# Row gather, cumulative sum along the rows, then a matrix product

A Trainium2 kernel in Tile, and a series of changes to it. Each change is traced through the code, then its result is given.

The kernel handles 256 tiles of 128 gathered rows, two tiles to a group, so 128 groups; GPSIMD issues one indirect DMA per tile into `g32`, and the scalar engine casts a group into one of four `g16` buffers. On the tensor engine `sums` multiplies a tile by the triangular matrix `ut` into PSUM `pa`, the vector engine's `carry` adds the running total and writes fp16 into `cst`, and `project` multiplies `cst` by `w16` into one of two `pb` buffers. The scalar engine's `drain` copies `pb` to `ob`, and the sync queue stores it. All order between engines comes from hand-written semaphores: `s_c` counts group casts, `s_a` sums, `s_d` carries, `s_b` projected groups and `s_e` drains. `Lane.need` emits a wait only when its value is above what that engine has already waited for.

## The reference

~~~python
import numpy as np
def setup_inputs():
    B, S, N, D = (16, 4096, 2048, 512)
    return {'x': np.random.randn(B, S, D).astype(np.float32), 'indices': np.sort(np.stack([np.random.choice(S, N, replace=False) for _ in range(B)]), axis=1).astype(np.int64), 'w': np.random.randn(D, D).astype(np.float32)}
def reference(x, indices, w):
    B, S, D = x.shape
    N = indices.shape[1]
    b_idx = np.arange(B)[:, None]
    gathered = x[b_idx, indices, :].copy()
    cs = np.cumsum(gathered, axis=1)
    return np.matmul(cs, w).astype(np.float32)
import numpy as _np_drawn
_drawn = setup_inputs
def setup_inputs():
    _np_drawn.random.seed(137565180)
    return _drawn()
~~~

## The kernel

This version passes the check below.

~~~python
from contextlib import ExitStack
import concourse.bass as bass
import concourse.tile as tile
from concourse import bass_utils, mybir
from concourse._compat import with_exitstack
P = 128
FP32 = mybir.dt.float32
FP16 = mybir.dt.float16
U32 = mybir.dt.uint32
class Lane:
    def __init__(self, eng):
        self.eng = eng
        self.seen = {}
    def need(self, sem, value):
        if value > 0 and self.seen.get(sem.num, 0) < value:
            self.eng.wait_ge(sem, value)
            self.seen[sem.num] = value
@with_exitstack
def kernel_body(
    ctx: ExitStack,
    tc: tile.TileContext,
    x: bass.AP,
    indices: bass.AP,
    w: bass.AP,
    out: bass.AP,
):
    nc = tc.nc
    B, S, D = x.shape
    N = indices.shape[1]
    R = 2
    Q = P // R
    DC = D // P
    NT = N // P
    T = B * NT
    G = T // R
    GB = NT // R
    KI = T // P
    FIRST = 2 * R
    NG = 16
    NH = 4
    NA = 4
    NB = 2
    NC = 4
    NO = 8
    AH = 2
    assert D == 512 and N % (R * P) == 0 and T % P == 0
    x_flat = x.rearrange("b s d -> (b s) d")
    const = ctx.enter_context(tc.tile_pool(name="const", bufs=1))
    ps = ctx.enter_context(tc.tile_pool(name="ps", bufs=1, space=bass.MemoryType.PSUM))
    idx_first = const.tile([P, FIRST, 2], U32)
    idx64 = const.tile([P, KI, 2 * P], U32)
    idxf = const.tile([P, KI, P], FP32)
    idxg = const.tile([P, KI, P], U32)
    w32 = const.tile([P, DC, D], FP32)
    w16 = const.tile([P, DC, D], FP16)
    ut = const.tile([P, R, Q], FP16)
    ident = const.tile([P, P], FP32)
    zeros = const.tile([P, D], FP16)
    spare = const.tile([P, 1], FP16)
    g32 = [const.tile([P, R, D], FP32, name=f"g32_{i}") for i in range(NG // R)]
    g16 = [const.tile([P, R, D], FP16, name=f"g16_{i}") for i in range(NH)]
    cst = [const.tile([P, DC, R, P], FP16, name=f"cst{i}") for i in range(NC)]
    ob = [const.tile([P, R, D], FP32, name=f"ob{i}") for i in range(NO)]
    pa = [ps.tile([P, DC, R, Q], FP32, name=f"pa{i}") for i in range(NA)]
    pb = [ps.tile([P, R, D], FP32, name=f"pb{i}") for i in range(NB)]
    ctx.enter_context(tc.tile_critical(no_gpsimd_drain=True))
    def sem(name):
        return tc.alloc_semaphore(name)
    s_z, s_ut, s_wc, s_if, s_pt, s_prep, s_c0, s_c1 = (
        sem(f"s_{n}") for n in ("z", "ut", "wc", "if", "pt", "prep", "c0", "c1")
    )
    s_first = [sem(f"s_first{k}") for k in range(2)]
    s_w = [sem(f"s_w{c}") for c in range(DC)]
    s_idx = [sem(f"s_idx{k}") for k in range(KI)]
    s_el = [sem(f"s_el{j}") for j in range(R)]
    s_ol = [sem(f"s_ol{j}") for j in range(R)]
    s_g = [sem(f"s_g{i}") for i in range(NG)]
    s_o = [sem(f"s_o{i}") for i in range(NO)]
    s_c = sem("s_c")
    s_a = sem("s_a")
    s_d = sem("s_d")
    s_b = sem("s_b")
    s_e = sem("s_e")
    pool, pe, dve, act, sp = (
        Lane(e) for e in (nc.gpsimd, nc.tensor, nc.vector, nc.scalar, nc.sync)
    )
    def gather(t):
        g, r = divmod(t, R)
        if g >= NG // R:
            pool.need(s_c0, R)
            pool.need(s_c, g - NG // R)
        if t < FIRST:
            pool.need(s_first[g], 16)
            ap = idx_first[:, t, 0:1]
        else:
            pool.need(s_prep, t // P + 1)
            ap = idxg[:, t // P, t % P : t % P + 1]
        nc.gpsimd.indirect_dma_start(
            out=g32[g % (NG // R)][:, r, :],
            out_offset=None,
            in_=x_flat,
            in_offset=bass.IndirectOffsetOnAxis(ap=ap, axis=0),
            element_offset=(t // NT) * S * D,
        ).then_inc(s_g[t % NG], 16)
    def cast(g):
        for t in range(R * g, R * g + R):
            act.need(s_g[t % NG], 16 * (t // NG + 1))
        nc.scalar.copy(out=g16[g % NH][:], in_=g32[g % (NG // R)][:]).then_inc(s_c, 1)
    def cast_tile(t, done):
        g, r = divmod(t, R)
        act.need(s_g[t % NG], 16 * (t // NG + 1))
        nc.scalar.copy(out=g16[g % NH][:, r], in_=g32[g % (NG // R)][:, r]).then_inc(done, 1)
    def sums(t):
        g, r = divmod(t, R)
        if g in (0, G - 1):
            pe.need(s_c1 if g else s_c0, r + 1)
        else:
            pe.need(s_c, g)
        pe.need(s_d, t - NA + 1)
        for c in range(DC):
            mm = nc.tensor.matmul(
                out=pa[t % NA][:, c],
                lhsT=g16[g % NH][:, r, c * P : (c + 1) * P],
                rhs=ut[:],
                start=(c == 0),
                stop=(c == DC - 1),
            )
        mm.then_inc(s_a, 1)
    def carry(t):
        g, r = divmod(t, R)
        dve.need(s_a, t + 1)
        dst = cst[g % NC][:, :, :, r * Q : (r + 1) * Q]
        if t % NT == 0:
            nc.vector.tensor_copy(out=dst, in_=pa[t % NA][:]).then_inc(s_d, 1)
            return
        e = (r - 1) % R
        last = cst[(t - 1) // R % NC][:, :, R - 1, e * Q + Q - 1 : e * Q + Q]
        dve.need(s_d, t)
        nc.vector.tensor_tensor(
            out=dst,
            in0=pa[t % NA][:],
            in1=last.unsqueeze(2).broadcast_to([P, DC, R, Q]),
            op=mybir.AluOpType.add,
        ).then_inc(s_d, 1)
    def project(g, j):
        pe.need(s_d, min(R * (g + 1) + j, T))
        for c in range(DC):
            mm = nc.tensor.matmul(
                out=pb[g % NB][:, j],
                lhsT=cst[g % NC][:, c, j, :],
                rhs=w16[:, c, :],
                start=(c == 0),
                stop=(c == DC - 1),
            )
        if j == R - 1 or g == G - 1:
            mm.then_inc(s_b, 1)
    def drain(g):
        act.need(s_b, g + 1)
        nc.scalar.copy(out=ob[g % NO][:], in_=pb[g % NB][:]).then_inc(s_e, 1)
    def store(g):
        b, h = divmod(g, GB)
        dst = out[b, h * R * P : (h + 1) * R * P, :].rearrange("(p j) d -> p j d", j=R)
        sp.need(s_e, g + 1)
        nc.sync.dma_start(out=dst, in_=ob[g % NO][:]).then_inc(s_o[g % NO], 16)
    def drain_last(j, lane, copy):
        g = G - 1
        lane.need(s_o[g % NO], 16 * (g // NO))
        lane.need(s_b, g + j + 1)
        copy(out=ob[g % NO][:, j], in_=pb[g % NB][:, j]).then_inc(s_el[j], 1)
    def store_last():
        b, h = divmod(G - 1, GB)
        dst = out[b, h * R * P : (h + 1) * R * P, :].rearrange("(p j) d -> p j d", j=R)
        for j in range(R):
            sp.need(s_el[j], 1)
            nc.sync.dma_start(out=dst[:, j], in_=ob[(G - 1) % NO][:, j]).then_inc(s_ol[j], 16)
    with nc.allow_non_contiguous_dma(reason="a few indices, one per partition"):
        for k, eng in enumerate((nc.sync, nc.scalar)):
            t = k * R
            eng.dma_start(
                out=idx_first[:, t : t + R, :],
                in_=indices[0, t * P : (t + R) * P]
                .bitcast(U32)
                .rearrange("(t p w) -> p t w", p=P, w=2),
            ).then_inc(s_first[k], 16)
    idx_rows = indices.bitcast(U32).rearrange("b (t q) -> (b t) q", q=2 * P)
    for k in range(KI):
        nc.sync.dma_start(
            out=idx64[:, k, :], in_=idx_rows[k * P : (k + 1) * P, :]
        ).then_inc(s_idx[k], 16)
    for c in range(DC):
        nc.sync.dma_start(out=w32[:, c, :], in_=w[c * P : (c + 1) * P, :]).then_inc(s_w[c], 16)
    for g in range(G - 1):
        store(g)
    store_last()
    for g in range(G - NO, G - 1):
        sp.need(s_o[g % NO], 16 * (g // NO + 1))
    for j in range(R):
        sp.need(s_ol[j], 16)
    nc.gpsimd.memset(ident[:], 1.0).then_inc(s_ut, 1)
    nc.gpsimd.memset(ut[:], 1.0).then_inc(s_ut, 1)
    pool.need(s_ut, 2)
    nc.gpsimd.affine_select(
        out=ident[:],
        in_=ident[:],
        compare_op=mybir.AluOpType.is_equal,
        fill=0.0,
        base=0,
        pattern=[[-1, P]],
        channel_multiplier=1,
    ).then_inc(s_ut, 1)
    nc.gpsimd.affine_select(
        out=ut[:],
        in_=ut[:],
        compare_op=mybir.AluOpType.is_ge,
        fill=0.0,
        base=0,
        pattern=[[1, R], [R, Q]],
        channel_multiplier=-1,
    ).then_inc(s_ut, 1)
    for t in range(T):
        gather(t)
    nc.gpsimd.drain()
    def busy(n):
        pe.need(s_z, 1)
        for _ in range(n):
            nc.tensor.matmul(
                out=pb[NB - 1][:, R - 1], lhsT=zeros[:, :P], rhs=zeros[:], start=True, stop=True
            )
    nc.vector.memset(zeros[:], 0.0).then_inc(s_z, 1)
    for k in range(KI):
        dve.need(s_idx[k], 16)
        nc.vector.tensor_copy(out=idxf[:, k, :], in_=idx64[:, k, 0::2]).then_inc(s_if, 1)
    busy(9)
    for k in range(KI):
        pe.need(s_ut, 3)
        pe.need(s_if, k + 1)
        nc.tensor.transpose(
            out=pb[k % NB][:, 0, :P], in_=idxf[:, k, :], identity=ident[:]
        ).then_inc(s_pt, 1)
    busy(5)
    for k in range(KI):
        dve.need(s_pt, k + 1)
        nc.vector.tensor_copy(out=idxg[:, k, :], in_=pb[k % NB][:, 0, :P]).then_inc(s_prep, 1)
    for c in range(DC // 2, DC):
        dve.need(s_w[c], 16)
        nc.vector.tensor_copy(out=w16[:, c, :], in_=w32[:, c, :]).then_inc(s_wc, 1)
    for t in range(T):
        carry(t)
    drain_last(0, dve, nc.vector.tensor_copy)
    pe.need(s_ut, 4)
    for t in range(R):
        sums(t)
    pe.need(s_prep, KI)
    pe.need(s_wc, DC)
    for j in range(R):
        project(0, j)
        sums(R + j)
    for t in range(2 * R, R * (AH + 1)):
        sums(t)
    for g in range(1, G - AH - 1):
        for j in range(R):
            sums(R * (g + AH) + j)
            project(g, j)
    pe.need(s_e, G - NB - 2)
    project(G - 3, 0)
    project(G - 3, 1)
    sums(T - 2)
    pe.need(s_e, G - NB - 1)
    project(G - 2, 0)
    sums(T - 1)
    project(G - 2, 1)
    pe.need(s_e, G - NB)
    project(G - 1, 0)
    project(G - 1, 1)
    act.need(s_z, 1)
    nc.scalar.copy(out=spare[:], in_=zeros[:, :1])
    for c in range(DC // 2):
        act.need(s_w[c], 16)
        nc.scalar.copy(out=w16[:, c, :], in_=w32[:, c, :]).then_inc(s_wc, 1)
    for t in range(R):
        cast_tile(t, s_c0)
    for g in range(1, AH + 1):
        cast(g)
    for g in range(G - 1):
        act.need(s_o[g % NO], 16 * (g // NO))
        if g + AH + 1 < G - 1:
            cast(g + AH + 1)
        elif g + AH + 1 == G - 1:
            for t in range(T - R, T):
                cast_tile(t, s_c1)
        drain(g)
    drain_last(1, act, nc.scalar.copy)
_INS = ['x', 'indices', 'w']
_OUTS = [((16, 2048, 512), 'float32')]
def kernel(**inputs):
    import numpy as _np
    import concourse.bacc as _bacc
    import concourse.tile as _tile
    from concourse import mybir as _mybir
    from concourse.bass_utils import run_bass_kernel_spmd as _run
    nc = _bacc.Bacc("TRN2", target_bir_lowering=False, num_devices=1)
    arrays, args = {}, []
    for name in _INS:
        a = _np.ascontiguousarray(inputs[name])
        if a.dtype.kind in "iu":
            a = a.astype(_np.int64)
        arrays[f"in_{name}_dram"] = a
        args.append(nc.dram_tensor(f"in_{name}_dram", a.shape, _mybir.dt.from_np(a.dtype), kind="ExternalInput").ap())
    for i, (shape, dtype) in enumerate(_OUTS):
        dt = _mybir.dt.from_np(_np.dtype(dtype))
        args.append(nc.dram_tensor(f"out_{i}_dram", shape, dt, kind="ExternalOutput").ap())
    with _tile.TileContext(nc) as tc:
        kernel_body(tc, *args)
    r = _run(nc, [arrays], core_ids=[0])
    got = tuple(r.results[0][f"out_{i}_dram"] for i in range(len(_OUTS)))
    return got[0]
~~~

## The check

Each version is built for the chip and then run in the instruction-level simulator with its race detector on. The run must end, and the outputs must be finite and agree with the reference within bounds. A version can fail by a data race (a PSUM bank conflict among them), a semaphore race, a deadlock, NaN or inf, wrong values, a read of memory that it has not written, or a refusal by the build. The simulator fills memory that was never written with NaN and refuses most reads of bytes that still belong to an earlier tile. Tile gives a tile its slot at its first write; tiles of one tag take their slots in the order in which the code first writes them, while other ready work may be reordered; a deadlock over slots is found when the kernel is built.

## Change 1, to the kernel above

This one passes the check and is taken as given; a later change starts from it.

~~~diff
--- before.py
+++ after.py
@@ -261,7 +261,7 @@
         for j in range(R):
             sums(R * (g + AH) + j)
             project(g, j)
-    pe.need(s_e, G - NB - 2)
+    pe.need(s_e, G - 2 - NB)
     project(G - 3, 0)
     project(G - 3, 1)
     sums(T - 2)
~~~

## Change 2, on top of change 1

~~~diff
--- before.py
+++ after.py
@@ -38,12 +38,12 @@
     FIRST = 2 * R
     NG = 16
     NH = 4
-    NA = 4
+    NA = 2
     NB = 2
     NC = 4
     NO = 8
     AH = 2
-    assert D == 512 and N % (R * P) == 0 and T % P == 0
+    assert R == 2 and D == 512 and N % (R * P) == 0 and T % P == 0
     x_flat = x.rearrange("b s d -> (b s) d")
     const = ctx.enter_context(tc.tile_pool(name="const", bufs=1))
     ps = ctx.enter_context(tc.tile_pool(name="ps", bufs=1, space=bass.MemoryType.PSUM))
@@ -53,7 +53,7 @@
     idxg = const.tile([P, KI, P], U32)
     w32 = const.tile([P, DC, D], FP32)
     w16 = const.tile([P, DC, D], FP16)
-    ut = const.tile([P, R, Q], FP16)
+    ut = const.tile([P, R, P], FP16)
     ident = const.tile([P, P], FP32)
     zeros = const.tile([P, D], FP16)
     spare = const.tile([P, 1], FP16)
@@ -61,7 +61,7 @@
     g16 = [const.tile([P, R, D], FP16, name=f"g16_{i}") for i in range(NH)]
     cst = [const.tile([P, DC, R, P], FP16, name=f"cst{i}") for i in range(NC)]
     ob = [const.tile([P, R, D], FP32, name=f"ob{i}") for i in range(NO)]
-    pa = [ps.tile([P, DC, R, Q], FP32, name=f"pa{i}") for i in range(NA)]
+    pa = [ps.tile([P, DC, R, P], FP32, name=f"pa{i}") for i in range(NA)]
     pb = [ps.tile([P, R, D], FP32, name=f"pb{i}") for i in range(NB)]
     ctx.enter_context(tc.tile_critical(no_gpsimd_drain=True))
     def sem(name):
@@ -116,34 +116,33 @@
             pe.need(s_c1 if g else s_c0, r + 1)
         else:
             pe.need(s_c, g)
-        pe.need(s_d, t - NA + 1)
+        pe.need(s_d, g - NA + 1)
         for c in range(DC):
             mm = nc.tensor.matmul(
-                out=pa[t % NA][:, c],
+                out=pa[g % NA][:, c] if r == 0 else pa[g % NA][:, c, :, Q:],
                 lhsT=g16[g % NH][:, r, c * P : (c + 1) * P],
-                rhs=ut[:],
-                start=(c == 0),
-                stop=(c == DC - 1),
+                rhs=ut[:] if r == 0 else ut[:, :, :Q],
+                start=(r == 0 and c * R * P % D == 0),
+                stop=(r == R - 1 and (c + 1) * R * P % D == 0),
             )
-        mm.then_inc(s_a, 1)
-    def carry(t):
-        g, r = divmod(t, R)
-        dve.need(s_a, t + 1)
-        dst = cst[g % NC][:, :, :, r * Q : (r + 1) * Q]
-        if t % NT == 0:
-            nc.vector.tensor_copy(out=dst, in_=pa[t % NA][:]).then_inc(s_d, 1)
+        if r == R - 1:
+            mm.then_inc(s_a, 1)
+    def carry(g):
+        dve.need(s_a, g + 1)
+        dst = cst[g % NC]
+        if g % GB == 0:
+            nc.vector.tensor_copy(out=dst[:], in_=pa[g % NA][:]).then_inc(s_d, 1)
             return
-        e = (r - 1) % R
-        last = cst[(t - 1) // R % NC][:, :, R - 1, e * Q + Q - 1 : e * Q + Q]
-        dve.need(s_d, t)
+        last = cst[(g - 1) % NC][:, :, R - 1, P - 1 : P]
+        dve.need(s_d, g)
         nc.vector.tensor_tensor(
-            out=dst,
-            in0=pa[t % NA][:],
-            in1=last.unsqueeze(2).broadcast_to([P, DC, R, Q]),
+            out=dst[:],
+            in0=pa[g % NA][:],
+            in1=last.unsqueeze(2).broadcast_to([P, DC, R, P]),
             op=mybir.AluOpType.add,
         ).then_inc(s_d, 1)
     def project(g, j):
-        pe.need(s_d, min(R * (g + 1) + j, T))
+        pe.need(s_d, min(g + 1 + j, G))
         for c in range(DC):
             mm = nc.tensor.matmul(
                 out=pb[g % NB][:, j],
@@ -214,7 +213,7 @@
         compare_op=mybir.AluOpType.is_ge,
         fill=0.0,
         base=0,
-        pattern=[[1, R], [R, Q]],
+        pattern=[[1, R], [R, P]],
         channel_multiplier=-1,
     ).then_inc(s_ut, 1)
     for t in range(T):
@@ -244,8 +243,8 @@
     for c in range(DC // 2, DC):
         dve.need(s_w[c], 16)
         nc.vector.tensor_copy(out=w16[:, c, :], in_=w32[:, c, :]).then_inc(s_wc, 1)
-    for t in range(T):
-        carry(t)
+    for g in range(G):
+        carry(g)
     drain_last(0, dve, nc.vector.tensor_copy)
     pe.need(s_ut, 4)
     for t in range(R):
@@ -261,7 +260,6 @@
         for j in range(R):
             sums(R * (g + AH) + j)
             project(g, j)
-    pe.need(s_e, G - 2 - NB)
     project(G - 3, 0)
     project(G - 3, 1)
     sums(T - 2)
~~~

The two tiles of a group now accumulate in one `pa` buffer with one `carry` per group, and the `s_e` wait before `project(G - 3, 0)` goes. Two things are to be checked: whether every `s_d` count awaited in `project` comes from `sums` calls placed earlier on the tensor queue, and whether `drain(G - 5)` is ordered before `project(G - 3, 0)` overwrites `pb`.

`carry(g)` now raises `s_d` once per group, and `project(g, j)` waits for `min(g + 1 + j, G)`. `project(0, 0)` asks for 1, which `carry(0)` gives after `sums(0)` and `sums(1)`. `project(0, 1)` asks for 2, the count of `carry(1)`, which waits for `s_a` at 2. `s_a` rises only under `if r == R - 1`, so its second increment belongs to `sums(3)`. The tensor queue holds `project(0, 0)`, `sums(2)`, `project(0, 1)`, `sums(3)`, in that order.

The circle closes. The tensor engine stands in `project(0, 1)` with `s_d` at 1, the vector engine stands in `carry(1)` with `s_a` at 1, and `sums(3)` is queued behind `project(0, 1)`. `drain(0)` waits for `s_b` and `store(0)` for `s_e`, both at 1.

At the second place `project(125, 0)` writes `pb[1]`, which `drain(123)` reads. The tensor engine's latest scalar count there is `s_c` at 126 from `cast(126)`, issued before `drain(123)`, so the two are unordered. That fault lies in the tail, beyond the first group where the queue stops.

Verdict: it deadlocks.

Result: the version deadlocked.

~~~text
DeadlockException: Deadlock detected!
simulate(): machine quiescent with 41 timeline(s) still parked — deadlock:
  core 0 I-110: parked on SemWait { wait: SyncWait { sync_type: semaphore, id: 148, ant_name: Some("s_e"), wait_mode: sem_ge_imm, wait_value: Some(1), wait_reg: None }, receive_overhead_ns: 0 }
  core 0 I-1310: parked on SemWait { wait: SyncWait { sync_type: semaphore, id: 145, ant_name: Some("s_a"), wait_mode: sem_ge_imm, wait_value: Some(2), wait_reg: None }, receive_overhead_ns: 11 }
  core 0 I-1702: parked on DeviceAcquire { device: Engine { engine: PE, component: WAIT_STAGE }, role: OTHER, parts: DeviceParts { mask: 65535, mode: 0 } }
  core 0 I-1702: parked on SemWait { wait: SyncWait { sync_type: semaphore, id: 146, ant_name: Some("s_d"), wait_mode: sem_ge_imm, wait_value: Some(2), wait_reg: None }, receive_overhead_ns: 29 }
[cut]
~~~

## Change 3, to the kernel above

~~~diff
--- before.py
+++ after.py
@@ -109,14 +109,19 @@
     def cast_tile(t, done):
         g, r = divmod(t, R)
         act.need(s_g[t % NG], 16 * (t // NG + 1))
+        act.need(s_a, R * (g - NH + 1))
         nc.scalar.copy(out=g16[g % NH][:, r], in_=g32[g % (NG // R)][:, r]).then_inc(done, 1)
-    def sums(t):
+    def sums(t, first=0):
         g, r = divmod(t, R)
-        if g in (0, G - 1):
-            pe.need(s_c1 if g else s_c0, r + 1)
-        else:
-            pe.need(s_c, g)
-        pe.need(s_d, t - NA + 1)
+        if isinstance(first, int):
+            if g in (0, G - 1):
+                pe.need(s_c1 if g else s_c0, r + 1)
+            else:
+                pe.need(s_c, g)
+            pe.need(s_ut, 4)
+            pe.need(s_d, t - NA + 1)
+        elif r == 0:
+            nc.tensor.wait_ge(s_c, first + g)
         for c in range(DC):
             mm = nc.tensor.matmul(
                 out=pa[t % NA][:, c],
@@ -128,6 +133,7 @@
         mm.then_inc(s_a, 1)
     def carry(t):
         g, r = divmod(t, R)
+        dve.need(s_b, R * (g - NC + 1))
         dve.need(s_a, t + 1)
         dst = cst[g % NC][:, :, :, r * Q : (r + 1) * Q]
         if t % NT == 0:
~~~

It adds an `s_a` wait to `cast_tile`, an `s_b` wait to `carry`, an `s_ut` wait to `sums`, and an unused `first` path. Two things are to be checked: whether `R * (g - NH + 1)` on `s_a` matches the `sums` that free `g16`, and whether `R * (g - NC + 1)` on `s_b` is reachable before `carry` of group `g` runs.

`cast_tile` runs for groups 0 and 127. For group 0 the value is -6 and `need` skips it. For group 127 it is `2 * (127 - 4 + 1)` = 248, and `s_a` rises once per tile, so 248 covers `sums(247)`, the last reader of group 123 in `g16[3]`. `sums(247)` is issued before `project(121, 1)`, and the scalar queue reaches `cast_tile(254, s_c1)` after `drain(123)`. This place holds. `pe.need(s_ut, 4)` was already met before `sums(0)`.

Before the last group `s_b` rises once per group, at `j == R - 1`, while `carry` asks for `R * (g - NC + 1)`. Group 4 asks for 2 and group 5 for 4; `project(1, 1)` and `project(3, 1)` supply them on `s_d` at 5 and 9, from `carry(4)` and `carry(8)`.

Group 6 asks for 6, so `carry(12)` waits for `project(5, 1)`. That call waits for `s_d` at `2 * 6 + 1` = 13, and the thirteenth increment is `carry(12)` itself. `s_d` stays at 12 and `s_b` at 5; `drain(5)` then waits for `s_b` at 6, and `store(5)` for `s_e` at 6.

Verdict: it deadlocks.

Result: the version deadlocked.

~~~text
DeadlockException: Deadlock detected!
simulate(): machine quiescent with 41 timeline(s) still parked — deadlock:
  core 0 I-122: parked on SemWait { wait: SyncWait { sync_type: semaphore, id: 148, ant_name: Some("s_e"), wait_mode: sem_ge_imm, wait_value: Some(6), wait_reg: None }, receive_overhead_ns: 0 }
  core 0 I-1348: parked on SemWait { wait: SyncWait { sync_type: semaphore, id: 147, ant_name: Some("s_b"), wait_mode: sem_ge_imm, wait_value: Some(6), wait_reg: None }, receive_overhead_ns: 11 }
  core 0 I-2319: parked on DeviceAcquire { device: Engine { engine: PE, component: WAIT_STAGE }, role: OTHER, parts: DeviceParts { mask: 65535, mode: 0 } }
  core 0 I-2319: parked on SemWait { wait: SyncWait { sync_type: semaphore, id: 146, ant_name: Some("s_d"), wait_mode: sem_ge_imm, wait_value: Some(13), wait_reg: None }, receive_overhead_ns: 29 }
[cut]
~~~

## Change 4, to the kernel above

~~~diff
--- before.py
+++ after.py
@@ -143,7 +143,9 @@
             op=mybir.AluOpType.add,
         ).then_inc(s_d, 1)
     def project(g, j):
-        pe.need(s_d, min(R * (g + 1) + j, T))
+        pe.need(s_wc, 1)
+        pe.need(s_d, R * (g + 1))
+        pe.need(s_e, g - NB + 1)
         for c in range(DC):
             mm = nc.tensor.matmul(
                 out=pb[g % NB][:, j],
~~~

In `project`, the `s_d` threshold becomes `R * (g + 1)` for both `j`, and waits on `s_wc` and on `s_e` at `g - NB + 1` are added. Two things are to be checked: whether `s_d` at `R * (g + 1)` covers every `carry` write to `cst[g % NC]` that `project` reads, and whether `drain` can always raise `s_e` to `g - NB + 1` before `project(g, j)`.

`cst[g % NC]` is filled by `carry(2 * g)` and `carry(2 * g + 1)`, and each raises `s_d` by one in tile order. `project(g, j)` reads 128 columns, 64 from each tile, for either `j`. The count `R * (g + 1)` is reached by the second of the two, so it covers both writes; for `g = 127` it is 256, which is `T`. The `sums` of both tiles stand earlier on the tensor queue. `pe.need(s_wc, 1)` emits nothing, since 4 was already awaited.

`pb[g % NB]` was last read by `drain(g - 2)`, whose increment brings `s_e` to `g - 1`, the value `g - NB + 1`. The Trainium skill ("PSUM — Partial Sum Buffer") states that an increment attached to an engine instruction fires on its completion, so that read has ended.

`drain(g - 2)` needs `s_b` at `g - 1`, from `project(g - 2, 1)`, earlier on the tensor queue. Ahead of it stand, where they exist, the casts of group `g + 1`, whose gathers ask for `s_c` at `g - 7`, and a wait for `store(g - 10)`. All these are older work, so the count is always reached.

Verdict: it passes the check.

Result: the version passed the check.

## Change 5, to the kernel above

~~~diff
--- before.py
+++ after.py
@@ -261,7 +261,6 @@
         for j in range(R):
             sums(R * (g + AH) + j)
             project(g, j)
-    pe.need(s_e, G - NB - 2)
     project(G - 3, 0)
     project(G - 3, 1)
     sums(T - 2)
~~~

The `s_e` wait at `G - NB - 2` ahead of `project(G - 3, 0)` is removed. Two things are to be checked: whether the `s_c` waits of the loop's last `sums` calls prove that `drain(G - 5)` has finished reading `pb[(G - 3) % NB]`, and whether the `s_d` wait inside `project(G - 3, 0)` carries any order against the scalar engine's `drain`.

The loop ends at `g = 124` with `sums(252)` and `sums(253)`, group 126, which wait for `s_c` at 126. `cast(126)` raises that count. On the scalar engine the trip `g = 123` issues `cast(126)` and then `drain(123)`. The Trainium skill ("PSUM — Partial Sum Buffer") gives this queue as strict FIFO, so the count proves everything through `drain(122)` and `cast(126)`. `drain(123)`, the reader of `pb[1]`, follows the increment and is not proved.

`project(125, 0)` writes `pb[1]` and waits for `s_d` at `min(252, 256)` = 252, the count of `carry(251)`. `carry` runs on the vector engine and waits for `s_a` from the tensor engine and for `s_d` from its own. That count carries no order against `drain(123)`.

When `project(125, 0)` starts, the tensor engine is thus ordered behind `cast(126)` and no later scalar instruction. Its first matmul may write `pb[1][:, 0]` while `drain(123)` reads the whole of `pb[1]`: two engines in one bank over the same partitions, and group 125 can replace rows of group 123 before they are copied.

Verdict: it fails with a data race.

Result: the version failed with a data race.

~~~text
PsumBankConflict: PSUM bank conflict (core 0): PE WRITE(pb1_100) and the earlier Activation READ(pb1_100) both use PSUM bank 6, partitions 0-31, and nothing orders them: the earlier instruction is Activation instruction #256 and engine PE is only synchronized with Activation instructions through #255. Two engines may not access one 2048-byte PSUM bank within the same 32-partition quadrant at the same time, reads included and whether or not their bytes overlap (here partitions 0-127 on Activation and 0-127 on PE): the bank is one single-ported RAM per partition and the hardware does not arbitrate. On trn2 the NEFF runs to completion and NRT reports TRAINIUM_NC_ERROR_TYPE_PSUM_COLLISION (NRT_EXEC_COMPLETED_WITH_ERR, code 1004), a colliding read can return corrupted data and a colliding Activation or DVE write is mostly dropped; measured for every pairing of a PE write, an Activation read or write and a DVE read or write in one block, clean across quadrants and across banks. Order the two with a semaphore wait, or put them on different banks. (neuron-cc's scheduler fences such pairs, in a pass concourse does not run; Tile serializes the accesses to each PSUM bank.)
[cut]
~~~
